# A change to a kernel

A Trainium2 kernel in raw Bass. Each change is traced through the code before it is run; then its result is given, and at the end why.

## The inputs

From the reference program:

~~~python
D_MODEL = 1024
BATCH = 1
SEQ = 256
DEPTH = 2
GRID_W = 64
CTX_LEN = 256
HEAD_DIM = 64
BLK = 128
WINDOW = 128
ROPE_THETA = 10000.0
EPS = 1e-6
NEG = -1e30
N_HEADS_A = 8
N_KV_A = 2
GROUP_A = N_HEADS_A // N_KV_A
N_HEADS_B = 8
N_KV_B = 2
GROUP_B = N_HEADS_B // N_KV_B
QA_W = N_HEADS_A * HEAD_DIM
KVA_W = N_KV_A * HEAD_DIM
QB_W = N_HEADS_B * HEAD_DIM
KVB_W = N_KV_B * HEAD_DIM
IN_AB = QA_W + 2 * KVA_W + QB_W + 2 * KVB_W
AB_SPLITS = (QA_W, QA_W + KVA_W, QA_W + 2 * KVA_W, QA_W + 2 * KVA_W + QB_W, QA_W + 2 * KVA_W + QB_W + KVB_W)
MIX_AB = QA_W + QB_W
N_HEADS_C = 8
DV_C = 2 * HEAD_DIM
IN_C = 3 * N_HEADS_C * DV_C
MIX_C = N_HEADS_C * DV_C
N_GROUPS = 4
EXPERTS_PER_GROUP = 8
N_EXPERTS = N_GROUPS * EXPERTS_PER_GROUP
TOP_K = 2
D_EXPERT = 512
N_EVEN = (DEPTH + 1) // 2
N_ODD = DEPTH // 2
NSA_HEADS = 8
NSA_KV_GROUPS = 2
NSA_HEAD_DIM = 64
NSA_BRANCHES = 3
CMP_BLOCK = 32
CMP_STRIDE = 16
CMP_HIDDEN = 256
SEL_BLOCK = 64
N_SELECT = 16
N_LOCAL = 2
MLA_HEADS = 8
def setup_inputs(seed=0):
    out = dict(first_inputs(seed))
    for name, value in second_inputs(seed + 1).items():
        if name != "x":
            out[name + "_2"] = value
    return out
def setup_inputs(seed=0):
    import zlib
    import numpy as np
    out = dict(_drawn_inputs(seed))
    spreads = {}
    factors = {'norm_mix': 3.235,
     'qn_a': 8.0,
     'kn_a': 8.0,
     'sink_a': 8.0,
     'qn_b': 8.0,
     'kn_b': 8.0,
     'qn_c': 6.568,
     'kn_c': 6.87,
     'lam_c': 2.722,
     'b_group': 5.61,
     'b_expert': 8.0,
     'cmp_pos_k_2': 7.8,
     'mla_q_norm_2': 8.0,
     'mla_kv_norm_2': 3.194,
     'nsa_out_norm_2': 4.353,
     'mla_out_norm_2': 4.192,
     'mlp_norm_2': 2.843}
    for name, (base, spread) in spreads.items():
        noise = np.random.default_rng([zlib.crc32(name.encode()), seed]).standard_normal(out[name].shape)
        drawn = base * np.exp(spread * noise) if base else spread * noise
        out[name] = __import__('jax').numpy.asarray(drawn.astype(out[name].dtype))
    for name, factor in factors.items():
        out[name] = (out[name] * factor).astype(out[name].dtype)
    return out
~~~

## The kernel

This version passes the check below. Parts that the changes do not touch are left out, as marked.

~~~python
from contextlib import ExitStack, contextmanager
import numpy as np
import concourse.bass as bass
from concourse import mybir
P = 128
D = 1024
KB = D // P
DEPTH = 2
SEQ = 256
CTX = 256
TOK = SEQ + CTX
HD = 64
NEG = -1e30
EPS = 1e-6
GROUPS, PER_GROUP, EXPERTS = 4, 8, 32
# ... lines 16 to 20 left out
SCALE = HD ** -0.5
MLA_D = 96
# ... lines 23 to 41 left out
    at, out = 0, {}
    for name, width in spec:
# ... lines 44 to 48 left out
    part = np.arange(P)
# ... lines 50 to 53 left out
    half = HD // 2
    inv = (np.float32(10000.0) ** (-np.arange(0, half, 2, dtype=np.float32) / half)).astype(np.float32)
    rows, cols = np.repeat(np.arange(4, dtype=np.float32), 64), np.tile(np.arange(64, dtype=np.float32), 4)
# ... lines 57 to 78 left out
    def __init__(self, sem, unit=1):
        self.sem, self.unit, self.n, self.laps = sem, unit, 0, []
    def value(self, back=0):
        value = (self.n - back) * self.unit
        if not self.laps:
            return max(value, 0)
        for i, per in self.laps:
            if per:
                value = value + i * (per * self.unit)
        return value
    def next(self, more=1):
        self.n += more
        return self.value()
# ... lines 92 to 103 left out
def build(nc, t):
    f32, i32 = mybir.dt.float32, mybir.dt.int32
    ALU, ACT, AX = mybir.AluOpType, mybir.ActivationFunctionType, mybir.AxisListType.X
# ... lines 107 to 109 left out
    with ctx:
        def sb(name, shape, dt=f32):
            return ctx.enter_context(nc.sbuf_tensor(name, shape, dt))
        def sem(name):
            return ctx.enter_context(nc.semaphore(name))
        par, con = sb("par", [P, par_w]), sb("con", [P, con_w])
        ring = sb("ring", [P, RING, CHUNK])
        X = sb("X", [P, 4, D])
        hT = sb("hT", [P, KB, TOK])
        gate = sb("gate", [P, 2, 2, D])
        rows = sb("rows", [P, 4, D])
        arena = sb("arena", [P, 18432])
        psum = ctx.enter_context(nc.psum_tensor("psum", [P, 8, 512], f32))
        def pa(name, at=0, width=None):
            o, w = par_at[name]
            return par[:, o + at:o + at + (width or w - at)]
        def co(name, at=0, width=None):
            o, w = con_at[name]
            return con[:, o + at:o + at + (width or w - at)]
# ... lines 129 to 133 left out
        gain8 = sb("gain8", [P, 6, HD])
        nsink = sb("nsink", [P, 8])
        lam = sb("lam", [P, 8])
# ... lines 137 to 139 left out
        scaler = sb("scaler", [P, 4, P])
        mhalf = sb("mhalf", [P, 8])
# ... lines 142 to 153 stand in the diff
        SQ, TX, TA, TB = rows[:, 1, 0:512], rows[:, 1, 512:1024], rows[:, 2, 0:512], rows[:, 2, 512:1024]
        KDUP = [rows[:, 3, 0:256], rows[:, 3, 256:512]]
        TMP = rows[:, 3, 512:1024]
        hrow = arena[:, 0:4096].rearrange("p (t n) -> p t n", t=4)
        facc = arena[:, 4096:8192].rearrange("p (t n) -> p t n", t=4)
        xgT = arena[:, 8192:10240].rearrange("p (b k n) -> p b k n", b=2, k=KB)
        pick = arena[:, 10240:11264].rearrange("p (b t n) -> p b t n", b=2, t=4)
        share = arena[:, 11264:12288].rearrange("p (b t n) -> p b t n", b=2, t=4)
# ... lines 162 to 168 left out
        PR = arena[:, 0:2 * IN2].rearrange("p (t n) -> p t n", t=2)
# ... lines 170 to 183 left out
        VM = spare[:, 2048:3072].rearrange("p (t n) -> p t n", t=2)
# ... lines 185 to 195 left out
        zeroed = sem("zeroed")
        loaded = [sem(f"loaded{i}") for i in range(RING)]
        used = sem("used")
        mm_v, v_free = sem("mm_v"), sem("v_free")
        mm_a, a_free = sem("mm_a"), sem("a_free")
        v_step, a_step, p_step = sem("v_step"), sem("a_step"), sem("p_step")
        c_ready, mod_row = sem("c_ready"), sem("mod_row")
        x_tile = sem("x_tile")
        x_ready, ss_ready, rs_done, xn_ready, gain_ready = (sem(n) for n in ("x_ready", "ss_ready", "rs_done", "xn_ready", "gain_ready"))
# ... lines 205 to 210 stand in the diff
        mod_loaded, mod_free, mod_product, mod_taken = (sem(n) for n in ("mod_loaded", "mod_free", "mod_product", "mod_taken"))
        diag_ready = sem("diag_ready")
        rounds_ready = sem("rounds_ready")
        late = [{n: sem(f"late_{n}{l}") for n in ("loaded", "free", "product", "v", "a", "step", "round", "added")} for l in range(2)]
        def row(src, off, n):
            return src[off:off + n]
        def cols512(w, c):
# ... lines 218 to 251 stand in the diff
                nk = P * (m + 1)
                q = [qT2[:, h // 2, P * m:P * m + P] for h in range(8)]
                out.append(dict(nk=16, heads=list(range(8)), mask=(0, co("cmp_add", at=16 * m, width=16)), sink=None, dv=HD, scale=SCALE,
                                scores=[(q[h], kC[:, h // 4, h % 2, :]) for h in range(8)], pv_all=vBD,
                                gate=(m, 0), keep=co("cmp_keep", at=16 * m, width=1), out=oA[:, m, 0:512], first=True))
                for kind in ("sel", "win", "mla"):
                    w = 0 if kind == "sel" else 1
                    for h0 in range(0, 8, 1024 // nk):
                        hs = list(range(h0, h0 + 1024 // nk))[:8]
                        g = dict(nk=nk, heads=hs, mask=(P * m, co("causal")), sink=None, dv=HD)
                        if kind == "mla":
                            g.update(scale=MLA_SCALE, out=oA[:, m, 512 + HD * h0:512 + HD * (hs[-1] + 1)],
                                     scores=[(qM[0:MLA_D, h, P * m:P * m + P], kM[0:MLA_D, h, 0:nk]) for h in hs],
                                     pv=[[VM[:, b, HD * h:HD * h + HD] for b in range(m + 1)] for h in hs])
                        else:
                            v0 = VW2 if w else VS2
                            g.update(scale=SCALE, out=oA[:, m, HD * h0:HD * (hs[-1] + 1)], gate=(m, 1 + w), first=False,
                                     scores=[(q[h], kSW[:, w, h // 4, h % 2, 0:nk]) for h in hs],
                                     pv=[[PR[:, b, v0 + HD * (h // 4):v0 + HD * (h // 4) + HD] for b in range(m + 1)] for h in hs])
                        out.append(g)
            return out
        AB = [dict(norm=[(0, 8, 0)], v=None, q=(0, 4, 0), k=None),
              dict(norm=[(0, 2, 1), (4, 4, 2)], v=(128, 128, 0), q=(256, 2, 4), k=(0, 0)),
              dict(norm=[(0, 4, 2), (4, 2, 3)], v=(384, 128, 128), q=(0, 2, 6), k=(256, 2))]
        def width(g):
            return g["nk"] * len(g["heads"])
        def flat(bank):
            return psum[:, bank:bank + 2, :].rearrange("p a n -> p (a n)")
        block = ctx.enter_context(nc.Block())
        @block.gpsimd
# ... lines 282 to 288 stand in the diff
            def rsqrt(out, total, n):
                pool.tensor_scalar(out, total, EPS * n, None, ALU.add).then_inc(p_step, 1)
# ... lines 291 to 295 left out
            def rsqrt_heads(jobs, n, width=8):
# ... lines 297 to 300 left out
            def pads2():
# ... lines 302 to 304 left out
                pool.memset(hv, 0.0).then_inc(zeroed, 1)
            def latents():
                for m in range(2):
                    rsqrt_heads(1, 256, 1)
                    rsqrt_heads(1, P, 1)
# ... lines 310 to 321 stand in the diff
                rsqrt_rows(2)
                if not l:
# ... lines 324 to 329 left out
        def _(act):
# ... lines 331 to 335 left out
            turned = Tally(att_t)
            job = [0]
            own = {}
            def so_far(sem):
                return own.setdefault(sem.name, Tally(sem)).next()
# ... lines 341 to 368 left out
            def norm(n, which, tiles):
                act.wait_ge(gain_ready, n + 1)
                for k in range(1, KB, 2):
                    act.wait_ge(mm_a, jobs.next())
                    bank = next_bank()
                    for a, b, r in [(0, 256, 1), (256, 512, 0)] if len(tiles) == 4 else [(0, 256, 0)]:
                        inst = act.activation(hT[:, k, a:b], bank[:, a:b], ACT.Identity,
                                              bias=modT[:, 24 * which + k, r:r + 1], scale=gain[:, which, k, r:r + 1])
                    inst.then_inc(a_free, 1)
                    act.wait_ge(a_free, so_far(a_free))
            def turned2(g):
                for k in range(1, KB, 2):
                    act.wait_ge(mm_a, jobs.next())
                    bank = next_bank()
                    act.activation(hT[:, k, 0:SEQ], bank[:, 0:SEQ], ACT.Copy, scale=g2[:, g + k:g + k + 1]).then_inc(a_free, 1)
                    act.wait_ge(a_free, so_far(a_free))
            def norm2(n, g):
# ... lines 386 to 392 stand in the diff
                    act.activation(kSW[64:128, which, :, 1, cols], k[64:128], ACT.Copy).then_inc(a_free, 1)
                    act.wait_ge(a_free, so_far(a_free))
                for c in range(4):
                    for m in range(2):
                        cols = slice(P * m, P * m + P)
                        act.wait_ge(mm_a, jobs.next())
                        bank = next_bank()
                        if c == 0:
                            act.activation(qT2[:, :, cols], bank.rearrange("p (h n) -> p h n", h=4), ACT.Copy).then_inc(a_free, 1)
# ... lines 402 to 445 left out
            def heads_ab():
                for j in range(12):
                    cols = slice(P * (j % 4), P * (j % 4) + P)
                    b = AB[j // 4]
                    act.wait_ge(mm_a, jobs.next())
                    bank = next_bank()
                    _, nq, q0 = b["q"]
# ... lines 453 to 462 stand in the diff
                for c in range(4):
                    for tile in range(4) if c >= 2 else (2, 3):
                        act.wait_ge(mm_a, jobs.next())
# ... lines 466 to 474 stand in the diff
                            act.wait_ge(a_free, so_far(a_free))
            def attention(groups):
                def exps(g):
                    act.wait_ge(att_m, exps_in.next())
                    b, nk, heads = (exps_in.n - 1) % 4, g["nk"], len(g["heads"])
                    s = psum[:, 2 * (b % 2):2 * (b % 2) + 2, :].rearrange("p a n -> p (a n)")
                    if g["sink"] is not None:
                        act.activation(esink[:, b, 0:heads], mx[:, b, 0:heads], ACT.Exp)
                    for u in range(heads):
                        inst = act.activation(probs[:, b % 2, nk * u:nk * u + nk], s[:, nk * u:nk * u + nk], ACT.Exp,
                                              bias=nbias[:, b, u:u + 1], scale=g["scale"], accum_out=psums[:, b, u:u + 1])
                    inst.then_inc(att_e, 1)
                    act.wait_ge(att_e, so_far(att_e))
                exps(groups[0])
                for n in range(len(groups)):
                    act.wait_ge(att_t, turned.next())
                    if width(groups[n]) == 1024:
                        act.activation(probsT[:, (turned.n - 1) % 2, 512:1024], psum[:, 5, :], ACT.Copy).then_inc(att_ta, 1)
                        act.wait_ge(att_ta, so_far(att_ta))
                    else:
                        act.activation(mark[:, 1:2], par[:, 0:1], ACT.Copy).then_inc(att_ta, 1)
# ... lines 496 to 501 stand in the diff
                act.wait_ge(exp_ready, so_far(exp_ready))
            def outputs_T(nt, gains=None):
                for k in range(1, KB, 2):
                    act.wait_ge(mm_a, jobs.next())
                    bank = next_bank()
                    scale = 1.0 if gains is None else gains[:, 0:1]
                    act.activation(hT[:, k, 0:P * nt], bank[:, 0:P * nt], ACT.Copy, scale=scale).then_inc(a_free, 1)
                    act.wait_ge(a_free, so_far(a_free))
            def moe(l):
# ... lines 511 to 514 left out
                for tile in range(nt):
                    inst = act.activation(route[:, 1, tile, 0:4], route[:, 0, tile, 0:4], ACT.Exp,
                                          bias=route[:, 2, tile, 0:1], accum_out=route[:, 2, tile, 1:2])
# ... lines 518 to 551 left out
                with laps(act, nt, {product: 5 * EXPERTS, mine: 3 * EXPERTS}) as r:
                    with act.If(count > r):
                        with laps(act, EXPERTS, {product: 5, mine: 3}):
# ... lines 555 to 558 left out
                            act.activation(siluG, psum[:, 4, :], ACT.Silu).then_inc(s["a"], 1)
                            act.wait_ge(s["a"], so_far(s["a"]))
                            act.wait_ge(s["product"], product.next(2))
                            act.activation(ySlot[:, 0:512], psum[:, 7, :], ACT.Copy).then_inc(s["a"], 1)
                            act.wait_ge(s["a"], so_far(s["a"]))
                            product.n += 1
                    act.end_ifs()
            start()
# ... lines 567 to 575 stand in the diff
            squares([0, 1, 2, 3])
            chunks.n += 8
            norm(2, 0, [0, 1, 2, 3])
            act.wait_ge(x_ready, 2)
# ... lines 580 to 586 stand in the diff
            for l in range(DEPTH):
                norm2(4 + 2 * l, G_ATTN + KB * l)
# ... lines 589 to 591 left out
                attention(groups_2())
# ... lines 593 to 599 left out
        def _(dve):
            jobs, chunks = Tally(mm_v), Tally(used)
            heads_done, norms_done = Tally(hs_done), Tally(rs_done)
            scored, expd, turned, valued = Tally(att_s), Tally(att_e), Tally(att_t), Tally(att_pv)
# ... lines 604 to 606 left out
            def so_far(sem):
                return own.setdefault(sem.name, Tally(sem)).next()
            def next_bank():
                job[0] += 1
                return psum[:, (job[0] - 1) % 4, :]
            def gains2():
                for name, at, n in (("attn_norm", G_ATTN, D), ("q_norm", G_Q, 256), ("kv_norm", G_KV, P),
                                    ("mix_norm", G_MIX, 512), ("mlp_norm", G_MLP, D)):
                    w = par_at[name][1]
                    inst = dve.tensor_scalar(g2[:, at:at + w], pa(name), n ** 0.5, None, ALU.mult)
                inst.then_inc(v_step, 1)
                dve.wait_ge(v_step, so_far(v_step))
# ... lines 619 to 625 stand in the diff
            def mod_gains(l, w):
                g = pa(("norm_mix", "norm_ffn")[w], at=KB * l, width=KB)[:, :, None].to_broadcast([P, KB, 2])
                dve.tensor_scalar(scale1[:, w, :, :], modT[:, 8 + 24 * w:16 + 24 * w, :], 1.0, D ** 0.5, ALU.add, ALU.mult).then_inc(v_step, 1)
# ... lines 629 to 639 left out
            def with_bias(l, c, bank):
                bias = pa("b_mod", at=6 * KB * l, width=6 * KB)[:, bass.ds(4 * c, 4), None].to_broadcast([P, 4, 2])
# ... lines 642 to 766 left out
            def attention(groups):
# ... lines 768 to 780 left out
                        dve.tensor_scalar(nbias[:, b, 0:heads], mx[:, b, 0:heads], -g["scale"], None, ALU.mult).then_inc(att_m, 1)
# ... lines 782 to 784 left out
                        dve.scalar_tensor_tensor(nbias[:, b, 0:heads], mx[:, b, 0:heads], -g["scale"], nsink[:, h:h + heads], ALU.mult, ALU.min).then_inc(v_step, 1)
# ... lines 786 to 788 left out
                def evac(g):
                    dve.wait_ge(att_t, turned.next())
                    w = min(512, width(g))
                    dve.tensor_copy(probsT[:, (turned.n - 1) % 2, 0:w], psum[:, 4, 0:w]).then_inc(att_tv, 1)
                    dve.wait_ge(att_tv, so_far(att_tv))
                def output(g):
                    dve.wait_ge(att_pv, valued.next())
                    dve.wait_ge(att_e, expd.next())
                    b, heads, dv = (valued.n - 1) % 4, len(g["heads"]), g["dv"]
                    den = psums[:, b, 0:heads]
# ... lines 799 to 801 left out
                    dve.reciprocal(rden[:, b, 0:heads], den).then_inc(v_step, 1)
                    dve.wait_ge(v_step, so_far(v_step))
                    o = psum[:, 6 + b % 2, 0:heads * dv].rearrange("p (u n) -> p u n", u=heads)
                    r = rden[:, b, 0:heads]
# ... lines 806 to 808 left out
                    if "gate" in g:
                        m, branch = g["gate"]
# ... lines 811 to 824 stand in the diff
                        dve.tensor_tensor(g["out"], g["out"], rows[:, 3, 0:heads * dv], ALU.add).then_inc(att_o, 1)
                        dve.wait_ge(att_o, so_far(att_o))
                    else:
                        dve.tensor_tensor(g["out"].rearrange("p (u n) -> p u n", u=heads), o,
                                     rden[:, b, 0:heads, None].to_broadcast([P, heads, dv]), ALU.mult).then_inc(att_o, 1)
                        dve.wait_ge(att_o, so_far(att_o))
                maxima(groups[0])
                for n in range(len(groups)):
                    if n + 1 < len(groups):
                        maxima(groups[n + 1])
                    evac(groups[n])
# ... lines 836 to 842 stand in the diff
                dve.tensor_tensor(LP[:, 0:128].rearrange("p (a n) -> p a n", a=2), lp[:, 0:4:2, :], lp[:, 1:4:2, :], ALU.mult).then_inc(v_step, 1)
                dve.wait_ge(v_step, so_far(v_step))
                dve.tensor_reduce(lam[:, 0:2], LP[:, 0:128].rearrange("p (a n) -> p a n", a=2), AX, ALU.add).then_inc(routed, 1)
                dve.wait_ge(routed, so_far(routed))
                dve.wait_ge(exp_ready, exp_in.next())
                dve.tensor_tensor(lam[:, 4:5], lam[:, 2:3], lam[:, 3:4], ALU.subtract).then_inc(v_step, 1)
                dve.wait_ge(v_step, so_far(v_step))
                dve.tensor_scalar(lam[:, 6:7], lam[:, 4:5], LAM_INIT, None, ALU.add).then_inc(v_step, 1)
                dve.wait_ge(v_step, so_far(v_step))
            def rms_rows(heads, scratch):
                o = [oA[:, tile, :].rearrange("p (h n) -> p h n", h=heads) for tile in range(2)]
                at = [1 + (heads_done.n + tile) % 2 for tile in range(2)]
# ... lines 855 to 865 left out
            def outputs_T(nt, gains=None):
                for k in range(0, KB, 2):
                    dve.wait_ge(mm_v, jobs.next())
                    bank = next_bank()
                    if gains is None:
                        inst = dve.tensor_copy(hT[:, k, 0:P * nt], bank[:, 0:P * nt])
                    else:
                        inst = dve.tensor_scalar(hT[:, k, 0:P * nt], bank[:, 0:P * nt], gains[:, 0:1], None, ALU.mult)
                    inst.then_inc(v_free, 1)
                    dve.wait_ge(v_free, so_far(v_free))
# ... lines 876 to 1258 left out
            def final_norm():
                dve.wait_ge(rs_done, norms_done.next())
                dve.wait_ge(final_in, 16)
                for m in range(2):
                    dve.tensor_scalar(rows[:, m, :], X[:, 2 + m, :], rstd[:, 0, m:m + 1], D ** 0.5, ALU.mult, ALU.mult).then_inc(v_step, 1)
                    dve.wait_ge(v_step, so_far(v_step))
                    dve.tensor_tensor(rows[:, m, :], rows[:, m, :], arena[:, 0:D], ALU.mult).then_inc(x_ready, 1)
# ... lines 1266 to 1271 left out
                mod_rows(c)
                mod_columns(0, c)
# ... lines 1274 to 1290 stand in the diff
            moe(1)
            for l in range(DEPTH):
# ... lines 1293 to 1296 left out
                attention(groups_2())
# ... lines 1298 to 1305 left out
        def _(pe):
            v_done, a_done = Tally(v_free), Tally(a_free)
            vi, ai, chunk = [0], [0], [0]
            chunk_in = [Tally(s, 16) for s in loaded]
            xn, rws, outs, picks = Tally(xn_ready), Tally(rows_ready), Tally(att_o), Tally(pick_ready)
            expd, tv, ta = Tally(att_e), Tally(att_tv), Tally(att_ta)
            mixed, choice = Tally(mod_row), Tally(chosen)
            def v_bank():
                v_done.n += 1
                vi[0] += 1
                return psum[:, (vi[0] - 1) % 4, :]
            def a_bank():
                a_done.n += 1
                ai[0] += 1
                return psum[:, 4 + (ai[0] - 1) % 4, :]
# ... lines 1321 to 1330 left out
            def transpose(out, in_):
                return pe.transpose(out, in_, ident)
# ... lines 1333 to 1432 left out
            def attention(groups):
                pe.wait_ge(v_free, v_done.value())
                pe.wait_ge(a_free, a_done.value())
                base = att_n[0]
                att_n[0] += len(groups)
                def scores(n):
                    g = groups[n]
                    if base + n >= 2:
                        pe.wait_ge(att_e, base + n - 1)
                    s = psum[:, 2 * ((base + n) % 2):2 * ((base + n) % 2) + 2, :].rearrange("p a n -> p (a n)")
                    for u, (q, k) in enumerate(g["scores"]):
                        inst = pe.matmul(s[:, g["nk"] * u:g["nk"] * u + g["nk"]], q, k, start=True, stop=True)
                    inst.then_inc(att_s, 1)
                def turn(n):
                    pe.wait_ge(att_e, base + n + 1)
                    if base + n:
                        pe.wait_ge(att_tv, base + n)
                        pe.wait_ge(att_ta, base + n)
                    p = probs[:, (base + n) % 2, :]
                    for b in range(width(groups[n]) // P):
                        inst = transpose(psum[:, 4 + b // 4, P * (b % 4):P * (b % 4) + P], p[:, P * b:P * b + P])
                    inst.then_inc(att_t, 1)
                def values(n):
                    g = groups[n]
                    pe.wait_ge(att_tv, base + n + 1)
                    pe.wait_ge(att_ta, base + n + 1)
                    if base + n >= 2:
                        pe.wait_ge(att_o, base + n - 1)
                    pT, dv, b = probsT[:, (base + n) % 2, :], g["dv"], 0
                    o = psum[:, 6 + (base + n) % 2, :]
                    if "pv_all" in g:
                        inst = pe.matmul(o, pT[:, 0:P], g["pv_all"].rearrange("p h n -> p (h n)"), start=True, stop=True)
                    for u, vs in enumerate(g.get("pv", [])):
                        for m, vb in enumerate(vs):
                            inst = pe.matmul(o[:, dv * u:dv * u + dv], pT[:, P * b:P * b + P], vb, start=m == 0, stop=m == len(vs) - 1)
                            b += 1
                    inst.then_inc(att_pv, 1)
                scores(0)
                for n in range(len(groups)):
                    if n + 1 < len(groups):
                        scores(n + 1)
                    if n:
                        values(n - 1)
# ... lines 1476 to 1496 stand in the diff
                    w = k512(weights(2))
# ... lines 1498 to 1669 left out
            def turn(parts):
                pe.wait_ge(rows_ready, rws.next())
                for part in parts:
                    pe.wait_ge(a_free, a_done.value(back=3))
                    bank = a_bank()
                    for j, x in enumerate(part):
                        inst = transpose(bank[0:x.shape[-1], P * j:P * j + P], x)
                    inst.then_inc(mm_a, 1)
# ... lines 1678 to 1762 left out
            def mlp():
# ... lines 1764 to 1785 left out
                for c in range(16):
                    w = weights(1)[0].rearrange("p (k n) -> p k n", k=2)
                    for f in range(2):
                        for m in range(2):
                            for h in range(2):
# ... lines 1791 to 1794 left out
                                elif f and c == 15:
                                    inst.then_inc(mm_v, 1)
# ... lines 1797 to 1799 left out
            for c in (0, 2):
                mod_products(c)
# ... lines 1802 to 1808 stand in the diff
            moe(0)
            for c in range(PAIRS // 2, MOD_BLOCKS, 2):
                mod_products(c)
                mod_folds(c)
# ... lines 1813 to 1819 stand in the diff
                norm(2)
                project2()
                compress()
                attention(groups_2())
# ... lines 1824 to 1936 left out
    heads = np.concatenate([g[n][0] for n in ("qn_a", "kn_a", "qn_b", "kn_b", "qn_c", "kn_c")])
# ... lines 1938 to 1970 left out
~~~

## The check

Each version is built for the chip and then run in the instruction-level simulator with its race detector on. The run must end, and the outputs must be finite and agree with the reference within bounds. A version can fail by a data race, a semaphore race, a deadlock, NaN or inf, wrong values, a read of memory that it has not written, or a refusal by the build. The simulator fills memory that was never written with NaN and refuses most reads of bytes that still belong to an earlier tile. The race detector takes semaphore waits and drains, with what follows from them, as order. Queue order serves between TensorE's matmuls and transposes, except in the row-tile case below; on another engine it does not order a compute instruction's write after an earlier compute instruction's read, whatever the distance. It also counts as data races, when nothing orders them, two engines on one PSUM bank and 32-partition quadrant, reads included; two matmuls from different row tiles of one tiling mode into one bank and quadrant; and two Pool instructions in which different Q7 cores both read or both write the same 16 partitions, the cores being counted from each operand's start partition. A wait on an engine's compute instruction covers its earlier compute instructions. Most reads of SBUF or PSUM bytes last written under another tensor's name are refused, padding included.

## Change 1, to the kernel above

~~~diff
--- before.py
+++ after.py
@@ -142,12 +142,14 @@
         nbias, psums, esink, rden, mx = (sb(n, [P, 4, 8]) for n in ("nbias", "psums", "esink", "rden", "mx"))
         mrow = arena[:, 9216:10240].rearrange("p (b n) -> p b n", b=2)
         qT = arena[:, 0:4096].rearrange("p (h n) -> p h n", h=8)
-        kP = arena[:, 4096:8192].rearrange("p (g s n) -> p g s n", g=4, s=2)
+        kD = arena[:, 4096:6144].rearrange("p (g n) -> p g n", g=4)
         vA = arena[:, 8192:9216].rearrange("p (t n) -> p t n", t=4)
         probs = arena[:, 12288:14336].rearrange("p (b n) -> p b n", b=2)
         probsT = arena[:, 14336:16384].rearrange("p (b n) -> p b n", b=2)
+        probs_ab = [arena[:, o:o + 1024] for o in (12288, 13312, 6144, 7168)]
+        probs_c = [arena[:, o:o + 1024] for o in (12288, 13312, 2048, 3072)]
         oA = rows
-        qP = arena[:, 0:4096].rearrange("p (h s n) -> p h s n", h=8, s=2)
+        qC = arena[:, 0:2048].rearrange("p (h n) -> p h n", h=8)
         kT = arena[:, 4096:8192].rearrange("p (h n) -> p h n", h=8)
         vC = arena[:, 8192:12288].rearrange("p (t n) -> p t n", t=4)
         R = [rows[:, 0, 0:512], rows[:, 0, 512:1024]]
@@ -205,6 +207,10 @@
         hs_ready, hs_done, rows_ready = sem("hs_ready"), sem("hs_done"), sem("rows_ready")
         att_s, att_m, att_e, att_t, att_tv, att_ta, att_pv, att_o = (
             sem(n) for n in ("att_s", "att_m", "att_e", "att_t", "att_tv", "att_ta", "att_pv", "att_o"))
+        ab_scored, ab_biased, ab_exp, ab_rden, ab_scaled, ab_turned, ab_tv, ab_ta, ab_pv, ab_out = (
+            sem("ab_" + n) for n in ("scored", "biased", "exp", "rden", "scaled", "turned", "tv", "ta", "pv", "out"))
+        c_scored, c_biased, c_exp, c_rden, c_scaled, c_mixed, c_turned, c_ta, c_pv, c_out = (
+            sem("c_" + n) for n in ("scored", "biased", "exp", "rden", "scaled", "mixed", "turned", "ta", "pv", "out"))
         routed, exp_ready, chosen, pick_ready, sil_ready = (
             sem(n) for n in ("routed", "exp_ready", "chosen", "pick_ready", "sil_ready"))
         final_in, c_in = sem("final_in"), sem("c_in")
@@ -218,34 +224,23 @@
             return [w[512 * h:512 * h + 512, 512 * c:512 * c + 512].rearrange("(k p) n -> p k n", p=P) for h in range(2)]
         def rows256(w, c):
             return w[256 * c:256 * c + 256, :].rearrange("(k p) n -> p k n", p=P)
-        def groups_ab():
+        def steps_ab():
             out = []
-            for tile in (2, 3):
-                for p in range(8):
-                    out.append(dict(tile=tile, nk=512, heads=[2 * p, 2 * p + 1]))
-            for tile in (0, 1):
-                for p in range(4):
-                    out.append(dict(tile=tile, nk=256, heads=list(range(4 * p, 4 * p + 4))))
+            for tile in (2, 3, 0, 1):
+                nk = 512 if tile >= 2 else 256
+                wide = 512 // nk
+                for kind in range(2):
+                    for j in range(4 // wide):
+                        out.append(dict(tile=tile, nk=nk, wide=wide, kind=kind, pair=j * wide, kv=2 * kind + j * wide // 2,
+                                        first=j == 0, last=j == 4 // wide - 1, unit=len(out), head=2 * j * wide))
+            unit = -1
             for g in out:
-                tile, nk = g["tile"], g["nk"]
-                g["scores"] = [(qT[:, h // 2, P * tile:P * tile + P], kP[:, h // 4, h % 2, 0:nk]) for h in g["heads"]]
-                local = tile >= 2 and g["heads"][0] < 8
-                g["mask"] = (256, co("window", 256 * (tile - 2), 256)) if local else None
-                g["sink"] = g["heads"][0] if g["heads"][0] < 8 else None
-                g["pv"] = [[vA[:, b, HD * (h // 4):HD * (h // 4) + HD] for b in range(nk // P)] for h in g["heads"]]
-                g["dv"], g["out"] = HD, oA[:, tile, HD * g["heads"][0]:HD * (g["heads"][-1] + 1)]
-                g["scale"] = SCALE
+                unit += g["first"]
+                g["unit"] = unit
             return out
-        def groups_c():
-            out = []
-            for tile in (0, 1):
-                for h in range(8):
-                    out.append(dict(
-                        nk=512, heads=[h, h], mask=None, sink=None, dv=P, scale=SCALE, diff=True,
-                        scores=[(qP[:, h, s, P * tile:P * tile + P], kT[:, h, :]) for s in range(2)],
-                        pv=[[vC[:, b, P * h:P * h + P] for b in range(4)]] * 2,
-                        out=oA[:, tile, P * h:P * h + P]))
-            return out
+        AB_STEPS = steps_ab()
+        AB_WIDE = sum(g["nk"] == 512 for g in AB_STEPS)
+        C_STEPS = [(tile, h) for tile in range(2) for h in range(8)]
         def groups_2():
             out = []
             for m in (0, 1):
@@ -282,7 +277,6 @@
         def _(pool):
             pool.dma_start(con[:, :], t["consts"]).then_inc(consts_in, 16)
             pool.memset(cpad[:, :, :], 0.0).then_inc(zeroed, 1)
-            pool.memset(kP, 0.0).then_inc(zeroed, 1)
             pool.memset(mhalf[:, :], -0.5).then_inc(p_step, 1)
             ss, hs, step = Tally(ss_ready), Tally(hs_ready), Tally(p_step)
             step.n = 1
@@ -310,12 +304,26 @@
             def pads():
                 pool.wait_ge(x_ready, 2)
                 rsqrt_rows(4)
-                pool.memset(qP, 0.0).then_inc(zeroed, 1)
+            def scale_ab():
+                for n, g in enumerate(AB_STEPS):
+                    pool.wait_ge(ab_rden, n + 1)
+                    nk = g["nk"]
+                    for u in range(2 * g["wide"]):
+                        p = probs_ab[n % 4][:, nk * u:nk * u + nk]
+                        inst = pool.tensor_scalar(p, p, rden[:, n % 4, u:u + 1], None, ALU.mult)
+                    inst.then_inc(ab_scaled, 1)
+            def scale_c():
+                for n in range(len(C_STEPS)):
+                    pool.wait_ge(c_rden, n + 1)
+                    p = probs_c[n % 4][:, 512:1024]
+                    pool.tensor_scalar(p, p, rden[:, n % 4, 1:2], None, ALU.mult).then_inc(c_scaled, 1)
             rsqrt_rows(4)
             rsqrt_heads(12, HD)
+            scale_ab()
             rsqrt_rows(4)
             pads()
             rsqrt_heads(2 * 2 + 2 * 4, HD)
+            scale_c()
             rsqrt_heads(2, P)
             rsqrt_rows(2)
             for l in range(DEPTH):
@@ -386,7 +394,7 @@
                 squares([2, 3])
                 turned2(g)
             def project2(l):
-                act.wait_ge(zeroed, 4)
+                act.wait_ge(zeroed, 2)
                 def halves(bank, which, cols):
                     k = bank[:, 0:256].rearrange("p (g n) -> p g n", g=2)
                     act.activation(kSW[0:64, which, :, 0, cols], k[0:64], ACT.Copy)
@@ -453,10 +461,7 @@
                     inst = act.activation(qT[:, q0:q0 + nq, cols], bank[:, 0:P * nq].rearrange("p (h n) -> p h n", h=nq), ACT.Copy)
                     if b["k"]:
                         g0 = b["k"][1]
-                        ks = bank[:, 256:512].rearrange("p (g n) -> p g n", g=2)
-                        act.wait_ge(zeroed, 2)
-                        act.activation(kP[0:64, g0:g0 + 2, 0, cols], ks[0:64], ACT.Copy)
-                        inst = act.activation(kP[64:128, g0:g0 + 2, 1, cols], ks[64:128], ACT.Copy)
+                        inst = act.activation(kD[:, g0:g0 + 2, cols], bank[:, 256:512].rearrange("p (g n) -> p g n", g=2), ACT.Copy)
                     inst.then_inc(a_free, 1)
                     act.wait_ge(a_free, so_far(a_free))
             def heads_c():
@@ -466,9 +471,7 @@
                         bank = next_bank().rearrange("p (h n) -> p h n", h=4)
                         if c < 2:
                             cols = slice(P * (tile - 2), P * (tile - 2) + P)
-                            act.wait_ge(zeroed, 3)
-                            act.activation(qP[0:64, 4 * c:4 * c + 4, 0, cols], bank[0:64], ACT.Copy)
-                            act.activation(qP[64:128, 4 * c:4 * c + 4, 1, cols], bank[64:128], ACT.Copy).then_inc(a_free, 1)
+                            act.activation(qC[:, 4 * c:4 * c + 4, cols], bank, ACT.Copy).then_inc(a_free, 1)
                             act.wait_ge(a_free, so_far(a_free))
                         else:
                             act.activation(kT[:, 4 * c - 8:4 * c - 4, P * tile:P * tile + P], bank, ACT.Copy).then_inc(a_free, 1)
@@ -496,6 +499,51 @@
                         act.wait_ge(att_ta, so_far(att_ta))
                     if n + 1 < len(groups):
                         exps(groups[n + 1])
+            def attention_ab():
+                def exps(n):
+                    g, b = AB_STEPS[n], n % 4
+                    act.wait_ge(ab_biased, n + 1)
+                    nk, heads = g["nk"], 2 * g["wide"]
+                    s = flat(2 * (n % 2))
+                    if not g["kind"]:
+                        act.activation(esink[:, b, 0:heads], mx[:, b, 0:heads], ACT.Exp)
+                    for u in range(heads):
+                        inst = act.activation(probs_ab[b][:, nk * u:nk * u + nk], s[:, nk * u:nk * u + nk], ACT.Exp,
+                                              bias=nbias[:, b, u:u + 1], accum_out=psums[:, b, u:u + 1])
+                    inst.then_inc(ab_exp, 1)
+                def evac(n):
+                    if AB_STEPS[n]["nk"] == 512:
+                        act.wait_ge(ab_turned, n + 1)
+                        act.activation(probsT[:, n % 2, 512:1024], psum[:, 5, :], ACT.Copy).then_inc(ab_ta, 1)
+                def finish(g):
+                    act.wait_ge(ab_pv, g["unit"] + 1)
+                    cols = slice(P * g["tile"], P * g["tile"] + P)
+                    act.activation(hT[:, 4 * g["kind"]:4 * g["kind"] + 4, cols],
+                                   psum[:, 6 + g["unit"] % 2, :].rearrange("p (k n) -> p k n", k=4), ACT.Copy).then_inc(ab_out, 1)
+                exps(0)
+                exps(1)
+                for n in range(len(AB_STEPS)):
+                    evac(n)
+                    if n + 2 < len(AB_STEPS):
+                        exps(n + 2)
+                    if n >= 2 and AB_STEPS[n - 2]["last"]:
+                        finish(AB_STEPS[n - 2])
+                finish(AB_STEPS[-1])
+            def attention_c():
+                def exps(n):
+                    b = n % 4
+                    act.wait_ge(c_biased, n + 1)
+                    for u in range(2):
+                        inst = act.activation(probs_c[b][:, 512 * u:512 * u + 512], psum[:, 2 * (n % 2) + u, :], ACT.Exp,
+                                              bias=nbias[:, b, u:u + 1], accum_out=psums[:, b, u:u + 1])
+                    inst.then_inc(c_exp, 1)
+                exps(0)
+                exps(1)
+                for n in range(len(C_STEPS)):
+                    act.wait_ge(c_turned, n + 1)
+                    act.activation(probsT[:, n % 2, 0:512], psum[:, 4 + n % 2, :], ACT.Copy).then_inc(c_ta, 1)
+                    if n + 2 < len(C_STEPS):
+                        exps(n + 2)
             def lam_exp():
                 act.wait_ge(routed, routing.next())
                 act.activation(lam[:, 2:4], lam[:, 0:2], ACT.Exp).then_inc(exp_ready, 1)
@@ -567,9 +615,8 @@
             lam_exp()
             norm(0, 0, [0, 1, 2, 3])
             heads_ab()
-            attention(groups_ab())
+            attention_ab()
             chunks.n += 24 + 6
-            outputs_T(4)
             gates(0)
             chunks.n += 4
             moe(0)
@@ -580,7 +627,7 @@
             gates(1)
             heads_c()
             chunks.n += 12
-            attention(groups_c())
+            attention_c()
             outputs_T(2, sub8)
             chunks.n += 4
             moe(1)
@@ -619,7 +666,9 @@
             def init():
                 dve.wait_ge(params_in, 16)
                 dve.wait_ge(consts_in, 16)
-                dve.tensor_scalar(gain8[:, :, :], pa("head_gain").rearrange("p (a n) -> p a n", a=6), HD ** 0.5, None, ALU.mult)
+                gains = pa("head_gain").rearrange("p (a n) -> p a n", a=6)
+                dve.tensor_scalar(gain8[:, 0:6:2, :], gains[:, 0:6:2, :], HD ** 0.5 * SCALE, None, ALU.mult)
+                dve.tensor_scalar(gain8[:, 1:6:2, :], gains[:, 1:6:2, :], HD ** 0.5, None, ALU.mult)
                 dve.tensor_scalar(nsink[:, :], pa("sink"), -1.0, None, ALU.mult)
                 dve.tensor_scalar(sub8[:, :], pa("subln"), (1 - LAM_INIT) * 128 ** 0.5, None, ALU.mult).then_inc(v_step, 1)
                 dve.wait_ge(v_step, so_far(v_step))
@@ -811,14 +860,7 @@
                         h = g["heads"][0]
                         dve.tensor_tensor(r, r, gs[:, m, 3 * h + branch:3 * (h + heads - 1) + branch + 1:3], ALU.mult).then_inc(v_step, 1)
                         dve.wait_ge(v_step, so_far(v_step))
-                    if g.get("diff"):
-                        dve.tensor_tensor(rden[:, b, 1:2], rden[:, b, 1:2], lam[:, 6:7], ALU.mult).then_inc(v_step, 1)
-                        dve.wait_ge(v_step, so_far(v_step))
-                        dve.tensor_scalar(TA2, o[:, 1, :], rden[:, b, 1:2], None, ALU.mult).then_inc(v_step, 1)
-                        dve.wait_ge(v_step, so_far(v_step))
-                        dve.scalar_tensor_tensor(g["out"], o[:, 0, :], rden[:, b, 0:1], TA2, ALU.mult, ALU.subtract).then_inc(att_o, 1)
-                        dve.wait_ge(att_o, so_far(att_o))
-                    elif "gate" in g and not g["first"]:
+                    if "gate" in g and not g["first"]:
                         part = rows[:, 3, 0:heads * dv].rearrange("p (u n) -> p u n", u=heads)
                         dve.tensor_tensor(part, o, r[:, :, None].to_broadcast([P, heads, dv]), ALU.mult).then_inc(v_step, 1)
                         dve.wait_ge(v_step, so_far(v_step))
@@ -836,7 +878,86 @@
                     if n:
                         output(groups[n - 1])
                 output(groups[-1])
-            TA2 = arena[:, 16384:16512]
+            def attention_ab():
+                def maxima(n):
+                    g, b = AB_STEPS[n], n % 4
+                    dve.wait_ge(ab_scored, n + 1)
+                    nk, heads = g["nk"], 2 * g["wide"]
+                    s = flat(2 * (n % 2)).rearrange("p (u n) -> p u n", u=heads)
+                    if g["kind"]:
+                        dve.tensor_reduce(nbias[:, b, 0:heads], s, AX, ALU.max, negate=True).then_inc(ab_biased, 1)
+                        return
+                    if g["tile"] >= 2:
+                        at = P if g["tile"] == 2 else 0
+                        part = s[:, :, CTX + at:CTX + at + P]
+                        m = co("window", at=SEQ * (g["tile"] - 2) + at, width=P)
+                        dve.tensor_tensor(part, part, m[:, None, :].to_broadcast([P, heads, P]), ALU.add).then_inc(v_step, 1)
+                        dve.wait_ge(v_step, so_far(v_step))
+                    dve.tensor_reduce(mx[:, b, 0:heads], s, AX, ALU.max, negate=True).then_inc(v_step, 1)
+                    dve.wait_ge(v_step, so_far(v_step))
+                    sink = nsink[:, g["head"]:g["head"] + heads].rearrange("p (t s) -> p s t", s=2)
+                    top, bias = (x[:, b, 0:heads].rearrange("p (s t) -> p s t", s=2) for x in (mx, nbias))
+                    dve.tensor_tensor(bias, top, sink, ALU.min).then_inc(v_step, 1)
+                    dve.wait_ge(v_step, so_far(v_step))
+                    dve.tensor_tensor(top, bias, sink, ALU.subtract).then_inc(ab_biased, 1)
+                def inverse(n):
+                    g, b = AB_STEPS[n], n % 4
+                    heads = 2 * g["wide"]
+                    dve.wait_ge(ab_exp, n + 1)
+                    den = psums[:, b, 0:heads]
+                    if not g["kind"]:
+                        dve.tensor_tensor(den, den, esink[:, b, 0:heads], ALU.add).then_inc(v_step, 1)
+                        dve.wait_ge(v_step, so_far(v_step))
+                    dve.reciprocal(rden[:, b, 0:heads], den).then_inc(ab_rden, 1)
+                def evac(n):
+                    dve.wait_ge(ab_turned, n + 1)
+                    if AB_STEPS[n]["nk"] == 512:
+                        dve.tensor_copy(probsT[:, n % 2, 0:512], psum[:, 4, :]).then_inc(ab_tv, 1)
+                    else:
+                        dve.tensor_copy(probsT[:, n % 2, :], flat(4)).then_inc(ab_tv, 1)
+                maxima(0)
+                maxima(1)
+                inverse(0)
+                for n in range(len(AB_STEPS)):
+                    if n + 2 < len(AB_STEPS):
+                        maxima(n + 2)
+                    if n + 1 < len(AB_STEPS):
+                        inverse(n + 1)
+                    evac(n)
+            def attention_c():
+                def maxima(n):
+                    dve.wait_ge(c_scored, n + 1)
+                    s = flat(2 * (n % 2)).rearrange("p (u n) -> p u n", u=2)
+                    dve.tensor_reduce(nbias[:, n % 4, 0:2], s, AX, ALU.max, negate=True).then_inc(c_biased, 1)
+                def inverse(n):
+                    b = n % 4
+                    dve.wait_ge(c_exp, n + 1)
+                    dve.reciprocal(rden[:, b, 0:2], psums[:, b, 0:2]).then_inc(v_step, 1)
+                    dve.wait_ge(v_step, so_far(v_step))
+                    dve.tensor_tensor(rden[:, b, 1:2], rden[:, b, 1:2], lam[:, 6:7], ALU.mult).then_inc(c_rden, 1)
+                def mix(n):
+                    p = probs_c[n % 4]
+                    dve.wait_ge(c_scaled, n + 1)
+                    dve.scalar_tensor_tensor(p[:, 0:512], p[:, 0:512], rden[:, n % 4, 0:1], p[:, 512:1024], ALU.mult, ALU.subtract).then_inc(c_mixed, 1)
+                def result(n):
+                    tile, h = C_STEPS[n]
+                    dve.wait_ge(c_pv, n + 1)
+                    dve.tensor_copy(oA[:, tile, P * h:P * h + P], psum[:, 6 + n % 2, 0:P]).then_inc(c_out, 1)
+                last = len(C_STEPS)
+                maxima(0)
+                maxima(1)
+                inverse(0)
+                for n in range(last):
+                    mix(n)
+                    if n + 2 < last:
+                        maxima(n + 2)
+                    if n + 1 < last:
+                        inverse(n + 1)
+                    if n >= 2:
+                        result(n - 2)
+                result(last - 2)
+                result(last - 1)
+                dve.wait_ge(c_out, last)
             LP = arena[:, 16512:17024]
             def differential():
                 lp = pa("lam").rearrange("p (a n) -> p a n", a=4)
@@ -1274,17 +1395,16 @@
             mod_gains(0, 0)
             norm(0, 0, [0, 1, 2, 3])
             heads_ab()
-            attention(groups_ab())
+            attention_ab()
             mod_rows(10)
             mod_columns(0, 10)
-            outputs_T(4)
             gate_diagonals(0)
             add_output(0, [0, 1, 2, 3])
             moe(0)
             mod_rest()
             norm(2, 0, [0, 1, 2, 3])
             heads_c()
-            attention(groups_c())
+            attention_c()
             rms_rows(8, [arena[:, 16384:17408], arena[:, 17408:18432]])
             outputs_T(2, sub8)
             add_output(0, [2, 3])
@@ -1476,21 +1596,108 @@
                     turn(n)
                 values(len(groups) - 1)
                 pe.wait_ge(att_o, att_n[0])
+            def attention_ab():
+                pe.wait_ge(v_free, v_done.value())
+                pe.wait_ge(a_free, a_done.value())
+                def half(x, s):
+                    return x[64 * s:64 * s + 64]
+                def scores(n):
+                    g = AB_STEPS[n]
+                    nk, cols = g["nk"], slice(P * g["tile"], P * g["tile"] + P)
+                    if n >= 2:
+                        pe.wait_ge(ab_exp, n - 1)
+                    for t in range(g["wide"]):
+                        for s in range(2):
+                            inst = pe.matmul(psum[:, 2 * (n % 2) + s, nk * t:nk * t + nk], half(qT, s)[:, 4 * g["kind"] + g["pair"] + t, cols],
+                                             half(kD, s)[:, g["kv"], 0:nk], start=True, stop=True)
+                    inst.then_inc(ab_scored, 1)
+                def evacuated(n):
+                    pe.wait_ge(ab_tv, n)
+                    pe.wait_ge(ab_ta, min(n, AB_WIDE))
+                def turn(n):
+                    pe.wait_ge(ab_scaled, n + 1)
+                    if n:
+                        evacuated(n)
+                    p = probs_ab[n % 4]
+                    for b in range(8):
+                        inst = transpose(psum[:, 4 + b // 4, P * (b % 4):P * (b % 4) + P], p[:, P * b:P * b + P])
+                    inst.then_inc(ab_turned, 1)
+                def values(n):
+                    g = AB_STEPS[n]
+                    evacuated(n + 1)
+                    if g["first"] and g["unit"] >= 2:
+                        pe.wait_ge(ab_out, g["unit"] - 1)
+                    blocks, wide = g["nk"] // P, g["wide"]
+                    pT = probsT[:, n % 2, :].rearrange("p (s t b n) -> p s t b n", s=2, t=wide, b=blocks)
+                    o = psum[:, 6 + g["unit"] % 2, P * g["pair"]:P * (g["pair"] + wide)]
+                    v = HD * g["kv"]
+                    for b in range(blocks):
+                        for s in range(2):
+                            inst = pe.matmul(half(o, s), vA[:, b, v:v + HD], pT[:, s, :, b, :], start=b == 0, stop=b == blocks - 1)
+                    if g["last"]:
+                        inst.then_inc(ab_pv, 1)
+                scores(0)
+                scores(1)
+                for n in range(len(AB_STEPS)):
+                    if n + 2 < len(AB_STEPS):
+                        scores(n + 2)
+                    turn(n)
+                    if n:
+                        values(n - 1)
+                values(len(AB_STEPS) - 1)
+            def attention_c():
+                pe.wait_ge(v_free, v_done.value())
+                pe.wait_ge(a_free, a_done.value())
+                def scores(n):
+                    tile, h = C_STEPS[n]
+                    if n >= 2:
+                        pe.wait_ge(c_exp, n - 1)
+                    for s in range(2):
+                        x = slice(64 * s, 64 * s + 64)
+                        inst = pe.matmul(psum[:, 2 * (n % 2) + s, :], qC[x, h, P * tile:P * tile + P], kT[x, h, :], start=True, stop=True)
+                    inst.then_inc(c_scored, 1)
+                def turn(n):
+                    pe.wait_ge(c_mixed, n + 1)
+                    if n >= 2:
+                        pe.wait_ge(c_ta, n - 1)
+                    for b in range(4):
+                        inst = transpose(psum[:, 4 + n % 2, P * b:P * b + P], probs_c[n % 4][:, P * b:P * b + P])
+                    inst.then_inc(c_turned, 1)
+                def values(n):
+                    h = C_STEPS[n][1]
+                    pe.wait_ge(c_ta, n + 1)
+                    if n >= 2:
+                        pe.wait_ge(c_out, n - 1)
+                    for b in range(4):
+                        inst = pe.matmul(psum[:, 6 + n % 2, 0:P], probsT[:, n % 2, P * b:P * b + P], vC[:, b, P * h:P * h + P], start=b == 0, stop=b == 3)
+                    inst.then_inc(c_pv, 1)
+                scores(0)
+                scores(1)
+                for n in range(len(C_STEPS)):
+                    if n + 2 < len(C_STEPS):
+                        scores(n + 2)
+                    turn(n)
+                    if n:
+                        values(n - 1)
+                values(len(C_STEPS) - 1)
+                pe.wait_ge(c_out, len(C_STEPS))
             def output(tiles, rows_in, gates_of=None):
                 nt = len(tiles)
-                pe.wait_ge(rows_ready, rws.next(rows_in))
-                for k in range(KB):
-                    if k % 2:
-                        pe.wait_ge(a_free, a_done.value(back=3))
-                        bank = a_bank()
-                    else:
-                        pe.wait_ge(v_free, v_done.value(back=3))
-                        bank = v_bank()
-                    for m in range(nt):
-                        inst = transpose(bank[:, P * m:P * m + P], oA[:, m, P * k:P * k + P])
-                    inst.then_inc(mm_a if k % 2 else mm_v, 1)
-                if gates_of is not None:
+                if gates_of is None:
+                    pe.wait_ge(rows_ready, rws.next(rows_in))
+                    for k in range(KB):
+                        if k % 2:
+                            pe.wait_ge(a_free, a_done.value(back=3))
+                            bank = a_bank()
+                        else:
+                            pe.wait_ge(v_free, v_done.value(back=3))
+                            bank = v_bank()
+                        for m in range(nt):
+                            inst = transpose(bank[:, P * m:P * m + P], oA[:, m, P * k:P * k + P])
+                        inst.then_inc(mm_a if k % 2 else mm_v, 1)
+                else:
                     gates(gates_of)
+                    pe.wait_ge(ab_out, 8)
                 pe.wait_ge(v_free, v_done.value())
                 pe.wait_ge(a_free, a_done.value())
                 for c in range(2):
@@ -1802,7 +2009,7 @@
                 mod_folds(c)
             norm(4)
             heads(3, lambda c: all4, turn_ab, modulate=True)
-            attention(groups_ab())
+            attention_ab()
             mod_products(10)
             mod_folds(10)
             output(all4, 0, gates_of=0)
@@ -1813,7 +2020,7 @@
             norm(4)
             gates(1)
             heads(6, lambda c: [2, 3] if c < 2 else all4, turn_c)
-            attention(groups_c())
+            attention_c()
             output([2, 3], 2)
             moe(1)
             for l in range(DEPTH):
~~~

### Trace

1. The diff, hunk by hunk.
- Views: kP becomes kD (arena 4096:6144). probs_ab uses 12288, 13312, 6144, 7168. probs_c uses 12288, 13312, 2048, 3072. qP becomes qC (0:2048).
- Semaphores: ten ab_*, ten c_*.
- Step lists replace the group lists.
- Pool: memsets of kP and qP go; scale_ab and scale_c arrive.
- ACT: zeroed wait 4→2, single copies into kD and qC, new attention_ab and attention_c, outputs_T(4) removed.
- DVE: gain8 split with SCALE, diff branch removed, new attention functions, outputs_T(4) removed.
- PE: new attention functions; `output` skips its transposes for layer AB and waits `ab_out` 8 after the gates.

2. Step list. Tiles 2 and 3 give 2 kinds × 4 steps, so 16 wide-key steps (nk 512, wide 1). Tiles 0 and 1 give 2 kinds × 2, so 8 steps (nk 256, wide 2). There are 24 steps and AB_WIDE=16. Units are first-to-last runs, 8 in all, numbered 0..7. Unit 6 is steps 20 and 21, unit 7 is steps 22 and 23. `kv` for wide 2, j=1, kind 1 is 2+1=3, which is right for pair 2.

3. Head order. Scores go to bank `2*(n%2)+s` at column nk*t, so column group u = s*wide+t holds head 2*(pair+t)+s. The sink view "p (t s) -> p s t" gives the same order. The probsT view (s t b n) is 2·1·4·128 or 2·2·2·128 = 1024. The value output half s lands on partitions 64s.., column block pair+t, which is head-pair order, so hT[4*kind+pair] is the transposed output. The layout agrees.

4. Arithmetic. gain8 rows 0, 2, 4 are qn_a, qn_b, qn_c and take SCALE, so exp needs no scale. mx holds −max, bias = min(−max, −sink), top = bias+sink, and esink = exp(sink−M). That is the former sink term. The mask now covers only one 128-key block; the omitted window constant would have to be zero in the query's own block. With WINDOW=128 a distance under 128 is inside the window, which is consistent.

5. Row tiles. Do the K=64 score matmuls from partitions 0:64 and 64:128 share a bank? s=0 uses banks 0 or 2, s=1 uses 1 or 3, for both t. Two row tiles never meet in one bank. The value matmuls have K=128 and two column tiles, partitions 0:64 and 64:128 of one bank, hence different quadrants. Per the Trainium skill's PSUM page, a start clears bits on the written quadrants only, so the interleaved b loop over s keeps both sums; later pairs clear bits but not the finished data.

6. Buffer reuse, n → n+4. scores(n+4) issues in PE trip n+2, after turn(n+1), which waits `ab_scaled` n+2. So probs, psums, mx, esink and rden of step n are finished before exps(n+4) or inverse(n+4). scores(n+2) waits `ab_exp` n+1, which releases its two banks. evac(n) waits `ab_turned` n+1, which covers values(n−2), so probsT is free. Closed.

7. Deadlock. ACT trip n: evac(n), exps(n+2), finish(n−2). exps(n+2) needs scores(n+2) from PE trip n, which needs exps(n), done in ACT trip n−2. turn(n) needs the scaling of n, from inverse(n) in DVE trip n−1. values(22), first of unit 7, waits `ab_out` 6; unit 5 ends at step 19 and its finish is in ACT trip 21, whose exps(23) needs only scores(23) from PE trip 21. No cycle.

8. Attention C. turn(n) waits `c_mixed` n+1 and `c_ta` n−1; values(n) waits `c_ta` n+1 and `c_out` n−1. mix is p0/d0 − lam·p1/d1, with p1 scaled by Pool. The function ends with `pe.wait_ge(c_out, len(C_STEPS))`, so banks 6 and 7 are read out before later PE work.

9. Counts. zeroed was cpad, kP, qP, hv = 4; without kP and qP it is 2, matching project2. The four mm_v and four mm_a jobs removed from `output` match the removed outputs_T(4) on DVE and ACT. `rws.next(0)` changed nothing before. kD's and qC's copies no longer wait for memsets, and every column read is written.

10. The end of attention_ab on PE. The old function ended with `pe.wait_ge(att_o, att_n[0])`, covering every PSUM read. The new one ends with `values(len(AB_STEPS) - 1)` and no wait. Which reads are then still open? Banks 0–3: turn(23) waits `ab_scaled` 24, which follows all exps. Banks 4–5: values(23) waits `evacuated(24)`. Banks 6–7: ACT finish(21) reads bank 6 (unit 6) in trip 23, and the final finish reads bank 7 (unit 7). PE's last `ab_out` wait was 6, so these two reads are unordered with what PE does next.

11. What PE does next: `mod_products(10)`, `mod_folds(10)`, then `output(all4, 0, gates_of=0)`, which runs `gates(gates_of)` and only afterwards `pe.wait_ge(ab_out, 8)`. On ACT, `gates(0)` follows attention_ab, while DVE has only gate_diagonals; so the gate banks appear to be evacuated by ACT. The ACT-side allocator is `a_bank`, `psum[:, 4 + (ai[0] - 1) % 4, :]`, with `a_free, a_done.value(back=3)` as guard. PE's gates body is left out.

12. Does the a_free guard order the gates behind finish? finish increments `ab_out`, not a_free. All earlier a_free jobs completed before attention, so with back=3 the first three a-banks pass at once. Three consecutive banks out of 4..7 always include 6 or 7. Only the fourth waits for an ACT gate evacuation, which follows finish in ACT's queue. diag_ready is set by DVE, whose last wait in attention is `ab_turned` 24; that does not follow finish(unit 6) or finish(unit 7) either. So PE would write a bank that ACT may still be reading. The Trainium skill's PSUM page says same bank and quadrant access by two engines is an error, reads included.

13. Could the old code have hit this? No: it waited att_o, and its transposes through a_bank came before the gates. The new wait stands one line too late for PSUM, though it does protect hT for the projection.

14. Weighing. The layouts, reuse waits and counts close. The open place is the reads of banks 6 and 7 by finish against the gate matmuls issued before `ab_out` 8. It rests on the unprinted gates body using a-banks, which ACT's gates(0) makes likely. The forecast is a data race on a PSUM bank.

Verdict before the run: it fails with a data race (chance of passing: 40 in 100).

### Result

The version failed with a data race.

~~~text
PsumBankConflict: PSUM bank conflict (core 0): PE WRITE(psum) and the earlier Activation READ(psum) both use PSUM bank 6, partitions 0-31, and nothing orders them: the earlier instruction is Activation instruction #135 and engine PE is only synchronized with Activation instructions through #134.
Prior Instruction I-591 : ACT Activation wait:S[ab_pv]>=7 out=[dt.float32@hT_set+128:[[4096, 128], [512, 4], [1, 128]]] in=[dt.float32@psum_set+3072:[[4096, 128], [1, 512]], 0, 1, 0] func=ActivationFunctionType.Copy  update:S[ab_out]++1
Current Instruction I-6084 :  PE Matmult wait:S[a_free]>=15 out=[dt.float32@psum_set+3072:[[4096, 128], [1, 512]]] in=[dt.float32@arena_set+16384:[[18432, 128], [1, 512]], dt.float32@con_set+1600:[[1902, 128], [1, 128]]] start_tensor_calc=True stop_tensor_calc=True tile_size=(128, 128) tile_position=(0, 0)  update:S[mm_a]++1
~~~

## Trying a fix

Steps 10 to 12 found it: Activation #135, waiting `ab_pv` 7, is `finish` for unit 6 reading bank 6; PE's `a_free` 15 matmul is likely the third gate job, synchronized only through #134. The `ab_out` 8 wait belongs at the end of `attention_ab`, before any further PSUM job.

~~~diff
--- before.py
+++ after.py
@@ -1646,4 +1646,5 @@
                         values(n - 1)
                 values(len(AB_STEPS) - 1)
+                pe.wait_ge(ab_out, 8)
             def attention_c():
                 pe.wait_ge(v_free, v_done.value())
~~~

Both final reads, of banks 6 and 7, now precede `mod_products(10)` and the gates. No deadlock follows: the last `finish` needs only `ab_pv` 8, which PE has already issued. The eight increments match eight units, and the later equal wait in `output` becomes harmless. `attention_c` already ends with its own wait. The risk is a second fault in left-out code or in the rewritten layout that this race hid. Chance of passing: 85 in 100.

The patched version passed the check.

The run confirms that the wait cures the race; nothing was run on a chip. It adds more order than the reported pair needs: `mod_products(10)` and `mod_folds(10)` now also wait for the last `finish`, giving up that overlap, as the old closing `att_o` wait did. Directly above `gates(gates_of)` is a later place; whether a wait there would be enough rests on the left-out bodies of `mod_products` and `mod_folds`, which must then not touch banks 6 and 7. The wait in `output` is now redundant. Calling the matmul a gate job rested on left-out lines.

## Why change 1 failed

The deciding rule, two engines on one bank and quadrant with nothing ordering them, is stated in the check and in the Trainium skill's PSUM page, which reports a hardware error and wrong data when such accesses overlap. Before the change, `pe.wait_ge(att_o, att_n[0])` closed the phase and protected these banks. On a chip the values could be wrong whenever the accesses overlap; this version was not run on one.

The trace in hindsight. The trace's forecast was right. Steps 10 to 12 decided it: the missing closing wait, the late `ab_out` 8, and `a_free` not covering `finish`. Step 12 is false in "Only the fourth waits for an ACT gate evacuation": the printed code takes `a_done.value(back=3)` before `a_bank()` adds one, so after N finished jobs the next four wait for N - 3 to N and all pass at once, and only the fifth waits for a gate evacuation. The first four a-bank jobs could therefore write banks 4 to 7, of which only 6 and 7 still had unordered reads. Both were exposed, which makes the hazard wider and leaves the forecast as it was.

Steps 11 and 12 rested on the left-out gates body; the message settles bank 6 and the `a_free` wait. The patched version passed, so no second fault was hidden behind this one in what the check tests.

To carry over. When a rewritten phase drops its closing wait on another engine's last PSUM reads, check that some wait still orders those reads before the next matmul that can reuse those banks, not merely before the next use of the result in SBUF.
